# A change to a kernel

A Trainium2 kernel in Tile for eight cores. Each change is traced through the code before it is run; then its result is given, and at the end why.

## The inputs

From the reference program:

~~~python
D_MODEL = 2048
BATCH = 1
SEQ = 256
DEPTH = 1
HEAD_DIM = 128
A_HEADS = 4
A_WIDTH = A_HEADS * HEAD_DIM
A_BLOCK = 256
A_TOPK = 3
A_QCHUNK = 32
RPE_BUCKETS = 32
RPE_MAX_DIST = 128
B_HEADS = 4
B_DK = 128
B_DV = 256
B_KWIDTH = B_HEADS * B_DK
B_VWIDTH = B_HEADS * B_DV
B_LOWRANK = 16
B_GATE_NORM = 16.0
B_CHUNK = 64
C_GROUPS = 4
C_GROUP_DIM = 128
C_WIDTH = C_GROUPS * C_GROUP_DIM
C_CHUNK = 128
N_BRANCH = 3
D_FF = 4 * D_MODEL
EPS = 1e-6
NEG_INF = -1e30
IN_WIDTHS = (A_WIDTH, A_WIDTH, A_WIDTH, B_KWIDTH, B_KWIDTH, B_VWIDTH, B_VWIDTH, B_LOWRANK, C_WIDTH, C_WIDTH, D_MODEL, D_MODEL, D_MODEL)
IN_WIDTH = sum(IN_WIDTHS)
kernel_name = "hybrid_moba_gla_gmlp_block"
_first_inputs = setup_float32
_narrow_inputs = setup_float32
~~~

The reference program's inputs, by name, type and shape, before any split over the cores:

~~~text
x: bfloat16 [1, 256, 2048]
rpe_table: bfloat16 [32, 4]
norm1_g: bfloat16 [1, 2048]
w_in: bfloat16 [1, 2048, 11792]
q_norm_g: bfloat16 [1, 128]
k_norm_g: bfloat16 [1, 128]
gla_lr_w: bfloat16 [1, 16, 512]
gla_lr_b: bfloat16 [1, 512]
gla_out_g: bfloat16 [1, 256]
sg_ln_g: bfloat16 [1, 512]
sg_ln_b: bfloat16 [1, 512]
sg_w: bfloat16 [1, 4, 128, 128]
sg_b: bfloat16 [1, 4, 128]
w_br_a: bfloat16 [1, 512, 2048]
w_br_b: bfloat16 [1, 1024, 2048]
w_br_c: bfloat16 [1, 512, 2048]
w_o: bfloat16 [1, 2048, 2048]
norm2_g: bfloat16 [1, 2048]
w_ff1: bfloat16 [1, 2048, 8192]
w_ff2: bfloat16 [1, 8192, 2048]
~~~

## The kernel

This version passes the check below. Parts that the changes do not touch are left out, as marked.

~~~python
import contextlib
import math
import numpy as np
import concourse.bass as bass
from concourse import mybir
BF = mybir.dt.bfloat16
F32 = mybir.dt.float32
ACT = mybir.ActivationFunctionType
OP = mybir.AluOpType
AX = mybir.AxisListType
EPS = 1e-6
NEG = -1e30
GROUP = [list(range(8))]
C8 = ("core_a", "core_b", "hbm")
def input_shard_spec():
    return {
        "w_br_a": (None, None, C8),
        "w_br_b": (None, None, C8),
        "w_br_c": (None, None, C8),
        "w_o": (None, None, C8),
        "norm2_g": (None, C8),
        "w_ff1": (None, None, C8),
    }
# ... lines 24 to 36 left out
def kernel(tc, ins, outs):
    nc = tc.nc
    out = outs[0][0]
    w_in = ins["w_in"][0].rearrange("(k p) c -> p k c", p=128)
    c_basis = nc.inline_tensor(_bias_basis(), name="c_basis")
    scr = nc.dram_tensor("bias_scr", [2, 128, 512], BF)
    DEP = mybir.DependencyInfo(mybir.DependencyClass.Sync, mybir.DependencyReason.DATA)
    chain = []
    holds = []
    def load(dst, src, depth=4):
        d = nc.sync.dma_start(out=dst, in_=src)
        for w in holds:
            tc.add_manual_dep(d.ins, w, DEP, reason="load behind exchange")
        holds.clear()
        if len(chain) >= depth:
            tc.add_manual_dep(d.ins, chain[-depth], DEP, reason="bounded loads in flight")
        chain.append(d.ins.name)
    with contextlib.ExitStack() as st:
        st.enter_context(tc.manual_schedule(engines={mybir.EngineType.SP, mybir.EngineType.PE, mybir.EngineType.Activation, mybir.EngineType.DVE}))
        K = st.enter_context(tc.sbuf_pool(name="keep", bufs=1))
        PG = st.enter_context(tc.psum_pool(name="pg", bufs=2))
        PT = st.enter_context(tc.psum_pool(name="pt", bufs=2))
        PM = st.enter_context(tc.psum_pool(name="pm", bufs=4))
        def mmt(w=512):
            return PM.tile([128, 512], F32, name="mm")
        def gt_():
            return PG.tile([128, 512], F32, name="gg")
        def trt():
            return PT.tile([128, 8, 128], BF, name="tr")
        wbr = K.tile([128, 16, 256], BF, name="wbr")
        wo = K.tile([128, 16, 256], BF, name="wo")
        w1 = K.tile([128, 16, 1024], BF, name="w1")
        w2 = K.tile([128, 4, 2048], BF, name="w2")
        w2c = K.tile([128, 8, 4, 256], BF, name="w2c")
        gth = K.tile([128, 6, 256], BF, name="gth")
        ypay = K.tile([128, 512], BF, name="ypay")
        yall = K.tile([128, 8, 512], BF, name="yall")
        mpay = K.tile([128, 512], BF, name="mpay")
        mx_ = [K.tile([128, 2080], BF, name=f"mall{j}") for j in range(2)]
        mall = [m[:, 0:2048].rearrange("p (r c) -> p r c", r=8) for m in mx_]
        rr = [mx_[0][:].rearrange("p (r c) -> p r c", r=8), mall[1]]
        hpay = K.tile([128, 512], BF, name="hpay")
        hall = [K.tile([128, 8, 256], BF, name=f"hall{j}") for j in range(2)]
        aall = [w[:].rearrange("p (r a) b -> p r (a b)", r=8) for w in (wbr, wo)]
        fall = [yall[:, 4 * t:4 * t + 4, :].rearrange("p a (b c) -> p (a b) c", b=2) for t in range(2)]
        xo = K.tile([128, 2, 256], BF, name="xo")
        xoT = K.tile([128, 2, 256], F32, name="xoT")
        g2 = K.tile([128, 2], F32, name="g2")
        g2h = K.tile([128, 2], F32, name="g2h")
        hrow = K.tile([128, 2, 256], F32, name="hrow")
        ssq = K.tile([128, 2], F32, name="ssq")
        w1v = ins["w_ff1"][0].rearrange("(k p) c -> p k c", p=128)
        w2v = ins["w_ff2"][0].rearrange("(r m p) c -> p r m c", p=128, m=8)
        def load_w1(q):
            for b in range(4):
                load(w1[:, 4 * b:4 * b + 4, q * 256:(q + 1) * 256], w1v[:, 4 * b:4 * b + 4, q * 256:(q + 1) * 256])
        def load_w2r(m):
            for b in range(2):
                load(w2[:, m, b * 1024:(b + 1) * 1024], w2v[:, bass.ds(pid, 1), 4 + m, b * 1024:(b + 1) * 1024].rearrange("p r c -> p (r c)"), 3)
        def load_w2c(r):
            load(w2c[:, r], w2v[:, r, 0:4, bass.ds(pid * 256, 256)], 3)
        ident = K.tile([128, 128], BF, name="ident")
        g2b = K.tile([128, 2], BF, name="g2b")
        uT = K.tile([128, 256], F32, name="uT")
        identf = K.tile([128, 128], F32, name="identf")
        g1r = K.tile([16, 128], BF, name="g1r")
        tab4 = K.tile([33, 4], BF, name="tab4")
        basis = w1[0:33, 8, 0:512]
        x = w1[:, 0:4, :].rearrange("p (t a) b -> p t (a b)", t=2)
        xv = ins["x"][0].rearrange("(t p) d -> p t d", p=128)
        for c in range(4):
            load(x[:, :, c * 512:(c + 1) * 512], xv[:, :, c * 512:(c + 1) * 512])
            if c == 0:
                nc.sync.dma_start(out=g1r[:], in_=ins["norm1_g"][0, :].rearrange("(k p) -> k p", p=128))
        nc.scalar.dma_start(out=tab4[0:32, :], in_=ins["rpe_table"][:, :])
        warm = w2[:, 0, 0:512]
        nc.vector.memset(warm, 0.0)
        pid = nc.partition_id()
        mhalf = K.tile([128, 2], F32, name="mhalf")
        nc.vector.memset(mhalf[:], -0.5)
        def rsq(ap):
            nc.gpsimd.tensor_tensor(out=ap, in0=ap, in1=mhalf[:, 0:ap.shape[1]], op=OP.pow)
        ones = K.tile([128, 128], F32, name="ones")
        nc.gpsimd.memset(ones[:], 1.0)
        nc.gpsimd.affine_select(out=identf[:], in_=ones[:], pattern=[[-1, 128]], compare_op=OP.is_equal, fill=0.0, base=0, channel_multiplier=1)
        nc.vector.tensor_copy(ident[:], identf[:])
        nc.gpsimd.dma_start(out=basis, in_=c_basis[:, :])
        nc.vector.memset(tab4[32:33, :], 1.0)
        with tc.collective(replica_groups=GROUP, shared_outs=[yall[:], wbr[:], wo[:]] + [m[:] for m in mx_] + [m[:] for m in hall], sems=11) as cc:
            def post(tag, gate_full, gate_half):
                for b in range(4):
                    load(wo[:, 4 * b:4 * b + 4], ins["w_o"][0].rearrange("(k p) c -> p k c", p=128)[:, 4 * b:4 * b + 4])
                def ya(i, t):
                    return yall[:, 1 + 4 * (i // 2), (i % 2) * 256 + t * 128:(i % 2) * 256 + t * 128 + 128]
                def yb_(i, t):
                    return yall[:, 2 * (i // 2), (i % 2) * 256 + t * 128:(i % 2) * 256 + t * 128 + 128]
                def yc(g, t):
                    return yall[:, 3 + 4 * t, g * 128:(g + 1) * 128]
                with tc.sbuf_pool(name="mid" + tag, bufs=1, reuse_waits="tile") as M:
                    def merge(t):
                        acc = None
                        for gi, src, base, n in ((0, ya, 0, 4), (2, yc, 12, 4), (1, yb_, 4, 8)):
                            ps = mmt()
                            for j in range(2):
                                for k in range(n):
                                    nc.tensor.matmul(ps[:, j * 128:(j + 1) * 128], lhsT=wbr[:, base + k, j * 128:(j + 1) * 128], rhs=src(k, t), start=(k == 0), stop=(k == n - 1))
                            m = M.tile([128, 256], F32, name=f"m{gi}", bufs=2)
                            nc.vector.scalar_tensor_tensor(out=m[:], in0=gth[:, gi * 2 + t, :], scalar=1.0, in1=ps[:, 0:256], op0=OP.add, op1=OP.mult)
                            if acc is not None:
                                dst = mpay[:, t * 256:(t + 1) * 256] if gi == 1 else m[:]
                                last = nc.vector.tensor_tensor(out=dst, in0=acc[:], in1=m[:], op=OP.add)
                            acc = m
                        inc = cc.remote_dma_broadcast_einops(mall[t], mpay[:, t * 256:(t + 1) * 256], remote_sem=cc.sems[1 + t], repeat="R p f -> S p R f")
                        cc.wait_inc(cc.sems[1 + t], inc, acquire=[mall[t]])
                        return last
                    def project(t):
                        ps = mmt()
                        for j in range(2):
                            for k in range(16):
                                nc.tensor.matmul(ps[:, j * 128:(j + 1) * 128], lhsT=wo[:, k, j * 128:(j + 1) * 128], rhs=mall[t][:, k // 2, (k % 2) * 128:(k % 2) * 128 + 128], start=(k == 0), stop=(k == 15))
                        if t == 1:
                            nc.scalar.activation(out=uT[:], in_=ps[:, 0:256], func=ACT.Copy, scale=0.5)
                        for j in range(2):
                            last = nc.vector.scalar_tensor_tensor(out=hpay[:, t * 256 + j * 128:t * 256 + (j + 1) * 128], in0=ps[:, j * 128:(j + 1) * 128], scalar=g2h[:, j:j + 1], in1=xoT[:, j, t * 128:(t + 1) * 128], op0=OP.mult, op1=OP.add)
                        inc = cc.remote_dma_broadcast_einops(hall[t][:], hpay[:, t * 256:(t + 1) * 256], remote_sem=cc.sems[3 + t], repeat="R p f -> S p R f")
                        cc.wait_inc(cc.sems[3 + t], inc, acquire=[hall[t][:]])
                        return last
                    def rows(t):
                        ps = mmt()
                        for k in range(16):
                            nc.tensor.matmul(ps[:, 0:256], lhsT=mall[t][:, k // 2, (k % 2) * 128:(k % 2) * 128 + 128], rhs=wo[:, k, :], start=(k == 0), stop=(k == 15))
                        nc.vector.scalar_tensor_tensor(out=hrow[:, t, :], in0=ps[:, 0:256], scalar=0.5, in1=xo[:, t, :], op0=OP.mult, op1=OP.add)
                        hj = M.tile([128, 256], F32, name="hj")
                        nc.scalar.activation(out=hj[:], in_=hrow[:, t, :], func=ACT.Square, accum_out=ssq[:, t:t + 1])
                    gate_full(2, 1)
                    gate_half(1, 0)
                    m0 = merge(0)
                    gate_half(1, 1)
                    nc.vector.tensor_copy(g2[:], g2b[:])
                    nc.vector.tensor_scalar(out=g2h[:], in0=g2[:], scalar1=0.5, scalar2=None, op0=OP.mult)
                    pt = trt()
                    for i in range(2):
                        for j in range(2):
                            nc.tensor.transpose(pt[:, j * 2 + i, :], xo[:, i, j * 128:(j + 1) * 128], ident[:])
                    for j in range(2):
                        nc.vector.tensor_scalar(out=xoT[:, j, :], in0=pt[:, j * 2:j * 2 + 2, :].rearrange("p a b -> p (a b)"), scalar1=g2[:, j:j + 1], scalar2=None, op0=OP.mult)
                    merge(1)
                    load_w1(0)
                    holds.append(m0.ins.name)
                    load_w1(1)
                    h0 = project(0)
                    rows(0)
                    h1 = project(1)
                    holds.append(h0.ins.name)
                    load_w1(2)
                    holds.append(h1.ins.name)
                    load_w1(3)
                with tc.sbuf_pool(name="late" + tag, bufs=1, reuse_waits="tile") as L:
                    act = L.tile([128, 4, 256], BF, name="act")
                    apay = [L.tile([128, 512], BF, name=f"ap{t}") for t in range(2)]
                    pp = [L.tile([128, 8, 260 if t == 0 else 256], BF, name=f"pp{t}") for t in range(2)]
                    fpay = L.tile([128, 2, 256], BF, name="fpay")
                    tot = L.tile([128, 2], F32, name="tot")
                    st4 = L.tile([128, 4], BF, name="st4")
                    def stats():
                        ps = gt_()
                        for j in range(2):
                            nc.tensor.transpose(ps[:, j * 128:(j + 1) * 128], uT[:, j * 128:(j + 1) * 128], identf[:])
                        nc.vector.tensor_tensor(out=hrow[:, 1, :], in0=ps[:, 0:256], in1=xo[:, 1, :], op=OP.add)
                        hj = L.tile([128, 256], F32, name="hj")
                        nc.scalar.activation(out=hj[:], in_=hrow[:, 1, :], func=ACT.Square, accum_out=ssq[:, 1:2])
                        nc.vector.tensor_copy(st4[:, 0:2], ssq[:])
                        nc.vector.tensor_tensor(out=st4[:, 2:4], in0=ssq[:], in1=st4[:, 0:2], op=OP.subtract)
                        nc.vector.tensor_copy(pp[0][:, :, 256:260], st4[:].rearrange("p (o c) -> p o c", o=1).to_broadcast([128, 8, 4]))
                    def ffn1(hh, t):
                        for b in range(2):
# ... lines 213 to 217 left out
                            rl = L.tile([128, 2, 128], F32, name="rl", bufs=2)
# ... lines 219 to 224 left out
                        if hh == 0:
                            inc = cc.remote_dma_broadcast_einops(aall[t], apay[t][:], remote_sem=cc.sems[5 + t], repeat="R p f -> S p R f")
                            cc.wait_inc(cc.sems[5 + t], inc, acquire=[aall[t]])
                    for m in range(4):
                        load_w2r(m)
# ... lines 230 to 236 left out
                    red = [L.tile([128, 256], F32, name=f"red{t}") for t in range(2)]
                    for t in range(2):
# ... lines 239 to 249 left out
                        inc = cc.remote_dma_broadcast_einops(rr[t], pp[t][:], remote_sem=cc.sems[7 + t], rearrange="R p S f -> S p R f")
                        cc.wait_inc(cc.sems[7 + t], inc, acquire=[rr[t]])
                    tot4 = L.tile([128, 4], F32, name="tot4")
                    nc.vector.tensor_reduce(out=tot4[:], in_=rr[0][:, :, 256:260].rearrange("p r t -> p t r"), axis=AX.X, op=OP.add)
# ... lines 254 to 257 left out
                    for t in range(2):
# ... lines 259 to 265 left out
                        inc = cc.remote_dma_broadcast_einops(fall[t], fpay[:, t, :], remote_sem=cc.sems[9 + t], repeat="R p f -> S p R f")
                        cc.wait_inc(cc.sems[9 + t], inc, acquire=[fall[t]])
                        nc.sync.dma_start(out=ov[t], in_=fall[t])
            with tc.sbuf_pool(name="early", bufs=1) as E:
                xT = E.tile([128, 16, 256], BF, name="xT")
                wbuf = E.tile([128, 16, 1024], BF, name="wbuf")
                wg = E.tile([128, 3, 16, 256], BF, name="wg")
                rstd = E.tile([128, 2], F32, name="rstd")
                rbc = E.tile([128, 256], F32, name="rbc")
                ss4 = E.tile([128, 2, 2], F32, name="ss4")
                rb = E.tile([128, 2, 128], F32, name="rb")
                g1T = E.tile([128, 16], F32, name="g1T")
                def front(heat):
# ... lines 279 to 284 left out
                    def sq(h, i):
                        nc.scalar.activation(out=w2[:, 3, 1024:2048], in_=x[:, i, h * 1024:(h + 1) * 1024], func=ACT.Square, accum_out=ss4[:, i, h:h + 1])
                    for c in range(8):
                        if c % 2 == 0:
                            ps = trt()[:, 0:4, :]
                        else:
                            ps = PG.tile([128, 8, 128], BF, name="gg")[:, 0:4, :]
                        for kk in range(2):
                            for i in range(2):
                                nc.tensor.transpose(ps[:, kk * 2 + i, :], x[:, i, (2 * c + kk) * 128:(2 * c + kk + 1) * 128], ident[:])
                        for _ in range(1):
                            nc.tensor.matmul(wps[:, 0:128], lhsT=warm[:, 0:128], rhs=warm[:, 0:128], start=True, stop=True)
                        if c in (3, 6):
                            for kk in range(2):
                                nc.scalar.activation(out=xT[:, 2 * c + kk, :], in_=ps[:, 2 * kk:2 * kk + 2, :].rearrange("p a b -> p (a b)"), func=ACT.Copy, scale=g1T[:, 2 * c + kk:2 * c + kk + 1])
                        else:
                            nc.vector.tensor_tensor(out=xT[:, 2 * c:2 * c + 2, :], in0=ps.rearrange("p (k i) t -> p k (i t)", i=2), in1=g1T[:, 2 * c:2 * c + 2].rearrange("p (k o) -> p k o", o=1).to_broadcast([128, 2, 256]), op=OP.mult)
                        if c in (0, 4):
                            sq(0, c // 4)
                    sq(1, 0)
                    sq(1, 1)
                def finish_rstd():
                    nc.vector.tensor_tensor(out=rstd[:], in0=ss4[:, :, 0], in1=ss4[:, :, 1], op=OP.add)
                    nc.vector.tensor_scalar(out=rstd[:], in0=rstd[:], scalar1=1.0 / 2048, scalar2=EPS, op0=OP.mult, op1=OP.add)
                    rsq(rstd[:])
                    nc.vector.tensor_copy(rb[:], rstd[:].rearrange("p (i o) -> p i o", o=1).to_broadcast([128, 2, 128]))
                def rbc_mm():
                    psr = mmt()
                    for i in range(2):
                        nc.tensor.matmul(psr[:, i * 128:(i + 1) * 128], lhsT=rb[:, i, :], rhs=identf[:], start=True, stop=True)
                    return psr
                def rbc_ev(psr):
                    nc.vector.tensor_copy(rbc[:], psr[:, 0:256])
                def make_rbc():
                    rbc_ev(rbc_mm())
                def load_gates():
                    for gi in (0, 2, 1):
                        off = 5648 + 2048 * gi
                        for b in range(4):
                            load(wg[:, gi, 4 * b:4 * b + 4], w_in[:, 4 * b:4 * b + 4, bass.ds(pid * 256 + off, 256)], 4 if gi == 0 else 3)
                    load_wbr()
                    nc.sync.dma_start(out=xo[:], in_=xv[:, :, bass.ds(pid * 256, 256)])
                    nc.sync.dma_start(out=g2b[:], in_=ins["norm2_g"][0, :].rearrange("(j p) -> p j", p=128))
                def gate_mm(ps, gi, j):
                    for k in range(16):
                        nc.tensor.matmul(ps[:, 0:256], lhsT=wg[:, gi, k, j * 128:(j + 1) * 128], rhs=xT[:, k, :], start=(k == 0), stop=(k == 15))
                        yield
                def gate_ev(ps, gi, j):
                    gl = E.tile([128, 256], F32, name="gl", bufs=2)
                    nc.vector.tensor_tensor(out=gl[:], in0=ps[:, 0:256], in1=rbc[:], op=OP.mult)
                    nc.scalar.activation(out=gth[:, gi * 2:gi * 2 + 2, j * 128:(j + 1) * 128], in_=gl[:].rearrange("p (t c) -> p t c", t=2), func=ACT.Tanh, scale=0.5)
                def gate_full(gi, j):
                    ps = gt_()
                    for _ in gate_mm(ps, gi, j):
                        pass
                    gate_ev(ps, gi, j)
                def gate_half(gi, t):
                    ps = gt_()
                    ts = slice(t * 128, (t + 1) * 128)
                    for j in range(2):
                        for k in range(16):
                            nc.tensor.matmul(ps[:, j * 128:(j + 1) * 128], lhsT=wg[:, gi, k, j * 128:(j + 1) * 128], rhs=xT[:, k, ts], start=(k == 0), stop=(k == 15))
                    gl = E.tile([128, 256], F32, name="gl", bufs=2)
                    nc.vector.tensor_tensor(out=gl[:].rearrange("p (j t) -> p j t", j=2), in0=ps[:, 0:256].rearrange("p (j t) -> p j t", j=2), in1=rbc[:, ts].rearrange("p (o t) -> p o t", o=1).to_broadcast([128, 2, 128]), op=OP.mult)
                    nc.scalar.activation(out=gth[:, gi * 2 + t, :], in_=gl[:], func=ACT.Tanh, scale=0.5)
                def gate_seq():
                    seq = ((0, 0), (0, 1), (2, 0))
                    pg = [gt_() for _ in range(2)]
                    for n in range(2):
                        yield from gate_mm(pg[n], *seq[n])
                    for n in range(2):
                        gate_ev(pg[n], *seq[n])
                    pg.append(mmt())
                    yield from gate_mm(pg[2], *seq[2])
                    gate_ev(pg[2], *seq[2])
                def send_y():
                    inc = cc.remote_dma_broadcast_einops(yall[:], ypay[:], remote_sem=cc.sems[0], repeat="R p f -> S p R f")
                    cc.wait_inc(cc.sems[0], inc, acquire=[yall[:]])
                fill = []
                def pump(n=10 ** 6):
                    for _ in range(n):
                        if next(fill[0], 1) == 1:
                            break
                def start_gates():
                    fill[:] = [gate_seq()]
                def load_wbr():
                    for n, base, cnt in (("w_br_a", 0, 4), ("w_br_c", 12, 4), ("w_br_b", 4, 8)):
                        for b in range(cnt // 4):
                            load(wbr[:, base + 4 * b:base + 4 * b + 4], ins[n][0].rearrange("(k p) c -> p k c", p=128)[:, 4 * b:4 * b + 4])
                def arm_b(A):
# ... lines 375 to 378 left out
                    lrw = A.tile([16, 128], BF, name="lrw")
                    lrb16 = A.tile([128, 1], BF, name="lrb16")
                    ong = A.tile([128, 256], BF, name="ong")
# ... lines 382 to 394 left out
                    gm = A.tile([128, 2, 64], F32, name="gm")
                    nc.gpsimd.affine_select(out=gm[:].rearrange("p a b -> p (a b)"), in_=ones[:], pattern=[[1, 128]], compare_op=OP.is_ge, fill=0.0, base=0, channel_multiplier=-1)
                    nc.gpsimd.affine_select(out=gm[:, 1, :], in_=gm[:, 1, :], pattern=[[0, 64]], compare_op=OP.is_ge, fill=0.0, base=-64, channel_multiplier=1)
                    gmi = A.tile([128, 128], mybir.dt.uint32, name="gmi")
                    nc.gpsimd.tensor_copy(gmi[:], gm[:].rearrange("p a b -> p (a b)"))
                    rmask = A.tile([128, 4, 64], F32, name="rmask")
                    nc.gpsimd.memset(rmask[:], 1.0)
                    nc.gpsimd.memset(rmask[:, :, 0:1], 0.0)
                    qz = A.tile([128, 3, 128], BF, name="qz")
                    nc.gpsimd.memset(qz[:], 0.0)
                    a_sb = A.tile([128, 2, 128], BF, name="a_sb")
                    nc.gpsimd.memset(a_sb[:], 0.0)
                    lrb = A.tile([128, 1], F32, name="lrb")
                    hr = A.tile([128, 2], F32, name="hr")
# ... lines 409 to 412 left out
                    lrs = A.tile([128, 2, 16], BF, name="lrs")
                    v = A.tile([128, 2, 256], BF, name="v")
# ... lines 415 to 417 left out
                    def k_mm(k0, k1):
                        for k in range(k0, k1):
                            nc.tensor.matmul(pk[:, 0:256], lhsT=wk[:, k, :], rhs=xT[:, k, :], start=(k == 0), stop=(k == 15))
# ... lines 421 to 423 left out
                    lrT = A.tile([16, 2, 128], BF, name="lrT")
# ... lines 425 to 432 left out
                    az = A.tile([128, 256], F32, name="az")
                    mz = A.tile([128, 256], F32, name="mz")
# ... lines 435 to 439 left out
                    bc = A.tile([128, 256], F32, name="bc")
                    nc.vector.tensor_tensor_scan(out=bc[:], data0=rmask[:].rearrange("p a b -> p (a b)"), data1=mz[:], initial=0.0, op0=OP.mult, op1=OP.add)
                    ep = A.tile([128, 256], F32, name="ep")
                    en = A.tile([128, 256], F32, name="en")
                    ed = A.tile([128, 256], F32, name="ed")
                    epr = A.tile([128, 256], F32, name="epr")
# ... lines 446 to 451 left out
                    kinv = A.tile([128, 256], BF, name="kinv")
                    kend = A.tile([128, 256], BF, name="kend")
                    qd = A.tile([128, 256], BF, name="qd")
# ... lines 455 to 458 left out
                    nc.vector.tensor_tensor(out=epr[:], in0=ep[:], in1=rbc[:], op=OP.mult)
                    pq = mmt()
                    for k in range(16):
                        nc.tensor.matmul(pq[:, 0:256], lhsT=wq[:, k, :], rhs=xT[:, k, :], start=(k == 0), stop=(k == 15))
                    nc.vector.scalar_tensor_tensor(out=qd[:], in0=pq[:, 0:256], scalar=128 ** -0.5, in1=epr[:], op0=OP.mult, op1=OP.mult)
                    nc.gpsimd.tensor_copy(qz[:, 0, 64:128], qd[:, 64:128])
                    nc.gpsimd.tensor_copy(qz[:, 1, 0:64], qd[:, 128:192])
                    nc.gpsimd.tensor_copy(qz[:, 2, 64:128], qd[:, 192:256])
                    pr = [gt_() for _ in range(2)]
                    rs = A.tile([128, 2, 256], F32, name="rs")
                    rl = A.tile([128, 2, 256], F32, name="rl")
                    nc.vector.tensor_scalar(out=hr[:], in0=rstd[:], scalar1=0.5, scalar2=None, op0=OP.mult)
                    def r_mm(i, k0, k1):
                        for k in range(k0, k1):
                            nc.tensor.matmul(pr[i][:, 0:256], lhsT=xT[:, k, i * 128:(i + 1) * 128], rhs=wr[:, k, :], start=(k == 0), stop=(k == 15))
                    def r_ev(i):
                        nc.scalar.activation(out=rs[:, i, :], in_=pr[i][:, 0:256], func=ACT.Tanh, scale=hr[:, i:i + 1])
                        nc.vector.scalar_tensor_tensor(out=rl[:, i, :], in0=pr[i][:, 0:256], scalar=hr[:, i:i + 1], in1=ong[:], op0=OP.mult, op1=OP.mult)
                        nc.vector.scalar_tensor_tensor(out=rs[:, i, :], in0=rs[:, i, :], scalar=1.0, in1=rl[:, i, :], op0=OP.add, op1=OP.mult)
                    ptr = trt()
                    for i in range(2):
                        nc.tensor.transpose(ptr[:, i, :], kend[:, i * 128:(i + 1) * 128], ident[:])
                    kes = A.tile([128, 2, 128], BF, name="kes")
                    nc.vector.tensor_copy(kes[:], ptr[:, 0:2, :])
                    r_mm(0, 0, 4)
                    pa = mmt()
                    for i in range(2):
                        sl = slice(i * 128, (i + 1) * 128)
                        nc.tensor.matmul(pa[:, sl], lhsT=kinv[:, sl], rhs=qd[:, sl], start=True, stop=True)
                    for i in range(2):
                        nc.vector.copy_predicated(out=a_sb[:, i, :], mask=gmi[:], data=pa[:, i * 128:(i + 1) * 128])
                    S = [A.tile([128, 256], BF, name=f"S{c}") for c in range(3)]
                    pS = [mmt() for _ in range(3)]
                    for c in range(3):
                        ps = pS[c][:, 0:256]
                        r0 = (c % 2) * 64
                        nc.tensor.matmul(ps, lhsT=kes[r0:r0 + 64, c // 2, :], rhs=v[r0:r0 + 64, c // 2, :], start=True, stop=True)
                        if c == 0:
                            nc.vector.tensor_copy(S[0][:], ps)
                        else:
                            e = c * 64 + 63
                            nc.vector.scalar_tensor_tensor(out=S[c][:], in0=S[c - 1][:], scalar=ep[:, e:e + 1], in1=ps, op0=OP.mult, op1=OP.add)
                    r_mm(0, 4, 16)
                    oss = A.tile([128, 2], F32, name="oss")
                    yb = A.tile([128, 2, 256], BF, name="yb")
# ... lines 504 to 517 left out
                    def y_ev(i):
                        r_ev(i)
                        nc.vector.scalar_tensor_tensor(out=yb[:, i, :], in0=po[i][:, 0:256], scalar=oss[:, i:i + 1], in1=rs[:, i, :], op0=OP.mult, op1=OP.mult)
# ... lines 521 to 534 left out
                def arm_a(A):
# ... lines 536 to 538 left out
                    qg16 = A.tile([128, 2], BF, name="qg16")
# ... lines 540 to 546 left out
                    tabb = A.tile([33, 2, 128], BF, name="tabb")
                    nc.vector.tensor_copy(tabb[:], tab4[:, bass.ds(a * 2, 2)].rearrange("p (h o) -> p h o", o=1).to_broadcast([33, 2, 128]))
                    nc.scalar.preload_act_table_set("exp_and_others")
                    finish_rstd()
                    def rows(w, mid=None):
                        ps = [mmt() for _ in range(2)]
                        for k in range(16):
                            if k == 12 and mid is not None:
                                mid()
                            for i in range(2):
                                nc.tensor.matmul(ps[i][:, 0:256], lhsT=xT[:, k, i * 128:(i + 1) * 128], rhs=w[:, k, :], start=(k == 0), stop=(k == 15))
                        return ps
                    pq = rows(wq)
                    bias = A.tile([128, 2, 2, 256], BF, name="bias")
                    qkg = A.tile([128, 1], F32, name="qkg")
                    qgf = A.tile([128, 2], F32, name="qgf")
                    nc.vector.tensor_copy(qgf[:], qg16[:])
                    nc.vector.tensor_scalar(out=qkg[:], in0=qgf[:, 0:1], scalar1=qgf[:, 1:2], scalar2=128 ** -0.5, op0=OP.mult, op1=OP.mult)
                    r2 = A.tile([128, 2, 2], F32, name="r2")
                    r1 = A.tile([128, 2, 2], F32, name="r1")
# ... lines 567 to 569 left out
                    qkT = A.tile([128, 2, 2, 256], BF, name="qkT")
                    qs = A.tile([128, 2, 2, 2], F32, name="qs")
                    mh4 = A.tile([128, 4], F32, name="mh4")
                    nc.gpsimd.memset(mh4[:], -0.5)
                    def norm(qi, pq):
                        s3 = qs[:, qi]
                        s4 = s3.rearrange("p i h -> p (i h)")
                        for i in range(2):
                            for hh in range(2):
                                qj = A.tile([128, 128], F32, name="qj", bufs=2)
# ... lines 580 to 584 left out
                        qn = A.tile([128, 2, 2, 128], BF, name="qn", bufs=2)
# ... lines 586 to 588 left out
                    def flip(qi, qn):
                        pt = trt()
                        for hh in range(2):
                            for i in range(2):
                                nc.tensor.transpose(pt[:, hh * 2 + i, :], qn[:, i, hh, :], ident[:])
                        src = pt[:, 0:4, :].rearrange("p (h i) t -> p h (i t)", h=2)
                        if qi == 0:
                            nc.vector.tensor_scalar(out=qkT[:, 0], in0=src, scalar1=qkg[:], scalar2=None, op0=OP.mult)
                        else:
                            nc.scalar.copy(qkT[:, 1], src)
                    qn = norm(0, pq)
                    rrs = A.tile([128, 2, 512], BF, name="rrs")
# ... lines 601 to 610 left out
                    v = A.tile([128, 2, 256], BF, name="va")
# ... lines 612 to 614 left out
                    pT = A.tile([128, 2, 3, 128], BF, name="pT")
                    units = [(hh, i) for hh in range(2) for i in range(2)]
                    ps_ = {}
                    def score(u):
                        hh, i = units[u]
                        n = 128 * (i + 1)
                        pc = mmt()
                        nc.tensor.matmul(pc[:, 0:n], lhsT=qkT[:, 0, hh, i * 128:(i + 1) * 128], rhs=qkT[:, 1, hh, 0:n], start=True, stop=True)
                        ps_[u] = (pc, n, i, hh, A.tile([128, 256], F32, name="sc", bufs=4), A.tile([128, 2], F32, name="mx", bufs=4), A.tile([128, 256], BF, name="p", bufs=4))
                    def expo(u):
                        pc, n, i, hh, sc, mx, p = ps_[u]
                        nc.vector.tensor_tensor(out=sc[:, 0:n], in0=pc[:, 0:n], in1=bias[:, i, hh, 0:n], op=OP.add)
                        nc.vector.tensor_reduce(out=mx[:, 0:1], in_=sc[:, 0:n], axis=AX.X, op=OP.max, negate=True)
                        nc.scalar.activation(out=p[:, 0:n], in_=sc[:, 0:n], func=ACT.Exp, bias=mx[:, 0:1], accum_out=mx[:, 1:2])
                    def soft(u):
                        pc, n, i, hh, sc, mx, p = ps_[u]
                        nc.vector.reciprocal(out=mx[:, 1:2], in_=mx[:, 1:2])
                        nc.vector.tensor_scalar(out=p[:, 0:n], in0=p[:, 0:n], scalar1=mx[:, 1:2], scalar2=None, op0=OP.mult)
                    def flip_p(u):
                        pc, n, i, hh, sc, mx, p = ps_[u]
                        pt = trt()
                        for b in range(i + 1):
                            nc.tensor.transpose(pt[:, b, :], p[:, b * 128:(b + 1) * 128], ident[:])
                        nc.scalar.copy(pT[:, hh, i:2 * i + 1, :], pt[:, 0:i + 1, :])
                    def outp(hh):
                        py = mmt()
                        vs = slice(hh * 128, hh * 128 + 128)
                        nc.tensor.matmul(py[:, 0:128], lhsT=v[:, 0, vs], rhs=pT[:, hh, 0, :], start=True, stop=True)
                        nc.tensor.matmul(py[:, 128:256], lhsT=v[:, 0, vs], rhs=pT[:, hh, 1, :], start=True, stop=False)
                        nc.tensor.matmul(py[:, 128:256], lhsT=v[:, 1, vs], rhs=pT[:, hh, 2, :], start=False, stop=True)
                        return nc.vector.tensor_copy(ypay[:, hh * 256:(hh + 1) * 256], py[:, 0:256])
# ... lines 646 to 665 left out
                    outp(0)
                    flip_p(3)
                    pump(5)
                    last = outp(1)
                    send_y()
                    holds.append(last.ins.name)
                    pump()
                def arm_c(A):
                    chain.clear()
                    half = pid // 4
                    wv, wu = wbuf[:, :, 0:512], wbuf[:, :, 512:1024]
                    lng = A.tile([128, 512], BF, name="lng")
                    lnb = A.tile([128, 512], BF, name="lnb")
                    sgb = A.tile([128, 512], BF, name="sgb")
                    sgw = A.tile([128, 4, 128], BF, name="sgw")
                    for w, off in ((wv, 5136), (wu, 4624)):
                        for b in range(8):
                            load(w[:, 2 * b:2 * b + 2], w_in[:, 2 * b:2 * b + 2, off:off + 512])
                        if off == 5136:
                            nc.sync.dma_start(out=sgw[:], in_=ins["sg_w"][0].rearrange("g t s -> t g s"))
                            nc.sync.dma_start(out=lng[:], in_=ins["sg_ln_g"][0:1, :].to_broadcast([128, 512]))
                            nc.sync.dma_start(out=lnb[:], in_=ins["sg_ln_b"][0:1, :].to_broadcast([128, 512]))
                            nc.sync.dma_start(out=sgb[:], in_=ins["sg_b"].rearrange("o g t -> o (g t)").to_broadcast([128, 512]))
                    load_gates()
                    nc.scalar.preload_act_table_set("gelu_apprx_tanh_and_others")
                    xc = A.tile([128, 16, 128], BF, name="xc")
                    for b in range(4):
                        nc.vector.tensor_copy(xc[:, 4 * b:4 * b + 4], xT[:, 4 * b:4 * b + 4, bass.ds(half * 128, 128)])
                    finish_rstd()
                    rc = A.tile([128, 1], F32, name="rc")
                    nc.vector.tensor_copy(rc[:], rstd[:, bass.ds(half, 1)])
                    cm = A.tile([128, 128], F32, name="cm")
                    nc.gpsimd.affine_select(out=cm[:], in_=ones[:], pattern=[[1, 128]], compare_op=OP.is_ge, fill=0.0, base=0, channel_multiplier=-1)
                    cmi = A.tile([128, 128], mybir.dt.uint16, name="cmi")
                    nc.gpsimd.tensor_copy(cmi[:], cm[:])
                    wT = A.tile([128, 4, 128], BF, name="wT")
                    nc.gpsimd.memset(wT[:], 0.0)
                    pv = mmt()
                    for k in range(16):
                        nc.tensor.matmul(pv[:], lhsT=xc[:, k, :], rhs=wv[:, k, :], start=(k == 0), stop=(k == 15))
                    make_rbc()
                    rbcc = A.tile([128, 128], F32, name="rbcc")
                    nc.vector.tensor_copy(rbcc[:], rbc[:, bass.ds(half * 128, 128)])
                    pt = trt()
                    for g in range(4):
                        nc.tensor.transpose(pt[:, g, :], sgw[:, g, :], ident[:])
                    for g in range(4):
                        nc.vector.copy_predicated(out=wT[:, g, :], mask=cmi[:], data=pt[:, g, :])
                    gv = A.tile([128, 512], F32, name="gv")
                    mu = A.tile([128, 4], F32, name="mu")
                    nc.scalar.activation(out=gv[:], in_=pv[:], func=ACT.Gelu_apprx_tanh, scale=rc[:], accum_out=mu[:, 0:1])
                    nc.vector.tensor_scalar(out=mu[:, 1:2], in0=mu[:, 0:1], scalar1=-1.0 / 512, scalar2=None, op0=OP.mult)
                    gj = A.tile([128, 512], F32, name="gj")
                    nc.scalar.activation(out=gj[:], in_=gv[:], func=ACT.Square, bias=mu[:, 1:2], accum_out=mu[:, 2:3])
                    nc.vector.tensor_scalar(out=mu[:, 2:3], in0=mu[:, 2:3], scalar1=1.0 / 512, scalar2=EPS, op0=OP.mult, op1=OP.add)
                    rsq(mu[:, 2:3])
                    nc.vector.tensor_scalar(out=gv[:], in0=gv[:], scalar1=mu[:, 1:2], scalar2=mu[:, 2:3], op0=OP.add, op1=OP.mult)
                    nc.vector.tensor_tensor(out=gv[:], in0=gv[:], in1=lng[:], op=OP.mult)
                    vl = A.tile([128, 512], BF, name="vl")
                    nc.vector.tensor_tensor(out=vl[:], in0=gv[:], in1=lnb[:], op=OP.add)
                    pu = mmt()
                    for g in range(4):
                        for k in range(16):
                            nc.tensor.matmul(pu[:, g * 128:(g + 1) * 128], lhsT=wu[:, k, g * 128:(g + 1) * 128], rhs=xc[:, k, :], start=(k == 0), stop=(k == 15))
                    pm = mmt()
                    for g in range(4):
                        nc.tensor.matmul(pm[:, g * 128:(g + 1) * 128], lhsT=vl[:, g * 128:(g + 1) * 128], rhs=wT[:, g, :], start=True, stop=True)
                    ul = A.tile([128, 4, 128], F32, name="ul")
                    nc.vector.tensor_tensor(out=ul[:], in0=pu[:].rearrange("p (g t) -> p g t", g=4), in1=rbcc[:].rearrange("p (o t) -> p o t", o=1).to_broadcast([128, 4, 128]), op=OP.mult)
                    nc.scalar.activation(out=ul[:], in_=ul[:], func=ACT.Gelu_apprx_tanh)
                    mx = A.tile([128, 512], F32, name="mxc")
                    nc.vector.tensor_tensor(out=mx[:], in0=pm[:], in1=sgb[:], op=OP.add)
                    last = nc.vector.tensor_tensor(out=ypay[:], in0=mx[:], in1=ul[:].rearrange("p g t -> p (g t)"), op=OP.mult)
                    send_y()
                    holds.append(last.ins.name)
                    start_gates()
                    pump()
                with tc.If(pid % 2 == 0) as even:
                    with tc.sbuf_pool(name="armb", bufs=1, reuse_waits="tile") as A:
                        arm_b(A)
                    post("b", gate_full, gate_half)
                with even.Else():
                    front(0)
                    with tc.If(pid % 4 == 1) as isa:
                        with tc.sbuf_pool(name="arma", bufs=1, reuse_waits="tile") as A:
                            arm_a(A)
                        post("a", gate_full, gate_half)
                    with isa.Else():
                        with tc.sbuf_pool(name="armc", bufs=1, reuse_waits="tile") as A:
                            arm_c(A)
                        post("c", gate_full, gate_half)
~~~

## The check

Each version is built for the chip and then run in the instruction-level simulator with its race detector on. The run must end, and the outputs must be finite and agree with the reference within bounds. A version can fail by a data race, a semaphore race, a deadlock, NaN or inf, wrong values, a read of memory that it has not written, or a refusal by the build. The simulator fills memory that was never written with NaN and refuses most reads of bytes that still belong to an earlier tile. Tile gives a tile its slot at its first write; tiles of one tag take their slots in the order in which the code first writes them, while other ready work may be reordered; a deadlock over slots is found when the kernel is built.

## Change 1, to the kernel above

~~~diff
--- before.py
+++ after.py
@@ -92,11 +92,12 @@
                 load(w1[:, 4 * b:4 * b + 4, q * 256:(q + 1) * 256], w1v[:, 4 * b:4 * b + 4, q * 256:(q + 1) * 256])
         def load_w2r(m):
             for b in range(2):
-                load(w2[:, m, b * 1024:(b + 1) * 1024], w2v[:, bass.ds(pid, 1), 4 + m, b * 1024:(b + 1) * 1024].rearrange("p r c -> p (r c)"), 3)
+                load(w2[:, m, b * 1024:(b + 1) * 1024], w2v[:, bass.ds(pid, 1), 4 + m, b * 1024:(b + 1) * 1024].rearrange("p r c -> p (r c)"))
         def load_w2c(r):
-            load(w2c[:, r], w2v[:, r, 0:4, bass.ds(pid * 256, 256)], 3)
+            load(w2c[:, r], w2v[:, r, 0:4, bass.ds(pid * 256, 256)])
         ident = K.tile([128, 128], BF, name="ident")
         g2b = K.tile([128, 2], BF, name="g2b")
+        hello = K.tile([16, 8, 16], BF, name="hello")
         uT = K.tile([128, 256], F32, name="uT")
         identf = K.tile([128, 128], F32, name="identf")
         g1r = K.tile([16, 128], BF, name="g1r")
@@ -108,6 +109,7 @@
             load(x[:, :, c * 512:(c + 1) * 512], xv[:, :, c * 512:(c + 1) * 512])
             if c == 0:
                 nc.sync.dma_start(out=g1r[:], in_=ins["norm1_g"][0, :].rearrange("(k p) -> k p", p=128))
+        nc.scalar.dma_start(out=g2b[:], in_=ins["norm2_g"][0, :].rearrange("(j p) -> p j", p=128))
         nc.scalar.dma_start(out=tab4[0:32, :], in_=ins["rpe_table"][:, :])
         warm = w2[:, 0, 0:512]
         nc.vector.memset(warm, 0.0)
@@ -122,7 +124,9 @@
         nc.vector.tensor_copy(ident[:], identf[:])
         nc.gpsimd.dma_start(out=basis, in_=c_basis[:, :])
         nc.vector.memset(tab4[32:33, :], 1.0)
-        with tc.collective(replica_groups=GROUP, shared_outs=[yall[:], wbr[:], wo[:]] + [m[:] for m in mx_] + [m[:] for m in hall], sems=11) as cc:
+        with tc.collective(replica_groups=GROUP, shared_outs=[hello[:], yall[:], wbr[:], wo[:]] + [m[:] for m in mx_] + [m[:] for m in hall], sems=12) as cc:
+            inc = cc.remote_dma_broadcast_einops(hello[:], ident[0:16, 0:16], remote_sem=cc.sems[11], repeat="R p f -> S p R f")
+            cc.wait_inc(cc.sems[11], inc, acquire=[hello[:]])
             def post(tag, gate_full, gate_half):
                 for b in range(4):
                     load(wo[:, 4 * b:4 * b + 4], ins["w_o"][0].rearrange("(k p) c -> p k c", p=128)[:, 4 * b:4 * b + 4])
@@ -172,14 +176,6 @@
                     gate_half(1, 0)
                     m0 = merge(0)
                     gate_half(1, 1)
-                    nc.vector.tensor_copy(g2[:], g2b[:])
-                    nc.vector.tensor_scalar(out=g2h[:], in0=g2[:], scalar1=0.5, scalar2=None, op0=OP.mult)
-                    pt = trt()
-                    for i in range(2):
-                        for j in range(2):
-                            nc.tensor.transpose(pt[:, j * 2 + i, :], xo[:, i, j * 128:(j + 1) * 128], ident[:])
-                    for j in range(2):
-                        nc.vector.tensor_scalar(out=xoT[:, j, :], in0=pt[:, j * 2:j * 2 + 2, :].rearrange("p a b -> p (a b)"), scalar1=g2[:, j:j + 1], scalar2=None, op0=OP.mult)
                     merge(1)
                     load_w1(0)
                     holds.append(m0.ins.name)
@@ -303,6 +299,16 @@
                             sq(0, c // 4)
                     sq(1, 0)
                     sq(1, 1)
+                def own_x():
+                    nc.vector.tensor_copy(g2[:], g2b[:])
+                    nc.vector.tensor_scalar(out=g2h[:], in0=g2[:], scalar1=0.5, scalar2=None, op0=OP.mult)
+                    nc.gpsimd.tensor_copy(xo[:], x[:, :, bass.ds(pid * 256, 256)])
+                    pt = trt()
+                    for i in range(2):
+                        for j in range(2):
+                            nc.tensor.transpose(pt[:, j * 2 + i, :], xo[:, i, j * 128:(j + 1) * 128], ident[:])
+                    for j in range(2):
+                        nc.vector.tensor_scalar(out=xoT[:, j, :], in0=pt[:, j * 2:j * 2 + 2, :].rearrange("p a b -> p (a b)"), scalar1=g2[:, j:j + 1], scalar2=None, op0=OP.mult)
                 def finish_rstd():
                     nc.vector.tensor_tensor(out=rstd[:], in0=ss4[:, :, 0], in1=ss4[:, :, 1], op=OP.add)
                     nc.vector.tensor_scalar(out=rstd[:], in0=rstd[:], scalar1=1.0 / 2048, scalar2=EPS, op0=OP.mult, op1=OP.add)
@@ -321,10 +327,8 @@
                     for gi in (0, 2, 1):
                         off = 5648 + 2048 * gi
                         for b in range(4):
-                            load(wg[:, gi, 4 * b:4 * b + 4], w_in[:, 4 * b:4 * b + 4, bass.ds(pid * 256 + off, 256)], 4 if gi == 0 else 3)
+                            load(wg[:, gi, 4 * b:4 * b + 4], w_in[:, 4 * b:4 * b + 4, bass.ds(pid * 256 + off, 256)])
                     load_wbr()
-                    nc.sync.dma_start(out=xo[:], in_=xv[:, :, bass.ds(pid * 256, 256)])
-                    nc.sync.dma_start(out=g2b[:], in_=ins["norm2_g"][0, :].rearrange("(j p) -> p j", p=128))
                 def gate_mm(ps, gi, j):
                     for k in range(16):
                         nc.tensor.matmul(ps[:, 0:256], lhsT=wg[:, gi, k, j * 128:(j + 1) * 128], rhs=xT[:, k, :], start=(k == 0), stop=(k == 15))
@@ -475,6 +479,7 @@
                         nc.scalar.activation(out=rs[:, i, :], in_=pr[i][:, 0:256], func=ACT.Tanh, scale=hr[:, i:i + 1])
                         nc.vector.scalar_tensor_tensor(out=rl[:, i, :], in0=pr[i][:, 0:256], scalar=hr[:, i:i + 1], in1=ong[:], op0=OP.mult, op1=OP.mult)
                         nc.vector.scalar_tensor_tensor(out=rs[:, i, :], in0=rs[:, i, :], scalar=1.0, in1=rl[:, i, :], op0=OP.add, op1=OP.mult)
+                    own_x()
                     ptr = trt()
                     for i in range(2):
                         nc.tensor.transpose(ptr[:, i, :], kend[:, i * 128:(i + 1) * 128], ident[:])
@@ -669,23 +674,26 @@
                     last = outp(1)
                     send_y()
                     holds.append(last.ins.name)
+                    own_x()
                     pump()
                 def arm_c(A):
                     chain.clear()
                     half = pid // 4
                     wv, wu = wbuf[:, :, 0:512], wbuf[:, :, 512:1024]
-                    lng = A.tile([128, 512], BF, name="lng")
-                    lnb = A.tile([128, 512], BF, name="lnb")
-                    sgb = A.tile([128, 512], BF, name="sgb")
+                    lng = gt_()
+                    lnb = gt_()
+                    cst = A.tile([1, 3, 512], BF, name="cst")
+                    one1 = A.tile([1, 128], BF, name="one1")
+                    nc.vector.memset(one1[:], 1.0)
                     sgw = A.tile([128, 4, 128], BF, name="sgw")
                     for w, off in ((wv, 5136), (wu, 4624)):
                         for b in range(8):
                             load(w[:, 2 * b:2 * b + 2], w_in[:, 2 * b:2 * b + 2, off:off + 512])
                         if off == 5136:
                             nc.sync.dma_start(out=sgw[:], in_=ins["sg_w"][0].rearrange("g t s -> t g s"))
-                            nc.sync.dma_start(out=lng[:], in_=ins["sg_ln_g"][0:1, :].to_broadcast([128, 512]))
-                            nc.sync.dma_start(out=lnb[:], in_=ins["sg_ln_b"][0:1, :].to_broadcast([128, 512]))
-                            nc.sync.dma_start(out=sgb[:], in_=ins["sg_b"].rearrange("o g t -> o (g t)").to_broadcast([128, 512]))
+                            nc.sync.dma_start(out=cst[:, 0, :], in_=ins["sg_ln_g"][0:1, :])
+                            nc.sync.dma_start(out=cst[:, 1, :], in_=ins["sg_ln_b"][0:1, :])
+                            nc.sync.dma_start(out=cst[:, 2, :], in_=ins["sg_b"].rearrange("o g t -> o (g t)"))
                     load_gates()
                     nc.scalar.preload_act_table_set("gelu_apprx_tanh_and_others")
                     xc = A.tile([128, 16, 128], BF, name="xc")
@@ -704,6 +712,9 @@
                     for k in range(16):
                         nc.tensor.matmul(pv[:], lhsT=xc[:, k, :], rhs=wv[:, k, :], start=(k == 0), stop=(k == 15))
                     make_rbc()
+                    sgb = mmt()
+                    for n, z in enumerate((lng, lnb, sgb)):
+                        nc.tensor.matmul(z[:], lhsT=one1[:], rhs=cst[:, n, :], start=True, stop=True)
                     rbcc = A.tile([128, 128], F32, name="rbcc")
                     nc.vector.tensor_copy(rbcc[:], rbc[:, bass.ds(half * 128, 128)])
                     pt = trt()
@@ -723,6 +734,7 @@
                     nc.vector.tensor_tensor(out=gv[:], in0=gv[:], in1=lng[:], op=OP.mult)
                     vl = A.tile([128, 512], BF, name="vl")
                     nc.vector.tensor_tensor(out=vl[:], in0=gv[:], in1=lnb[:], op=OP.add)
+                    own_x()
                     pu = mmt()
                     for g in range(4):
                         for k in range(16):
@@ -734,7 +746,8 @@
                     nc.vector.tensor_tensor(out=ul[:], in0=pu[:].rearrange("p (g t) -> p g t", g=4), in1=rbcc[:].rearrange("p (o t) -> p o t", o=1).to_broadcast([128, 4, 128]), op=OP.mult)
                     nc.scalar.activation(out=ul[:], in_=ul[:], func=ACT.Gelu_apprx_tanh)
                     mx = A.tile([128, 512], F32, name="mxc")
-                    nc.vector.tensor_tensor(out=mx[:], in0=pm[:], in1=sgb[:], op=OP.add)
+                    nc.vector.tensor_copy(mx[:], pm[:])
+                    nc.vector.tensor_tensor(out=mx[:], in0=mx[:], in1=sgb[:], op=OP.add)
                     last = nc.vector.tensor_tensor(out=ypay[:], in0=mx[:], in1=ul[:].rearrange("p g t -> p (g t)"), op=OP.mult)
                     send_y()
                     holds.append(last.ins.name)
~~~

### Trace

**Step 1. The hunks in order.**
- `load_w2r`, `load_w2c` and the gate loads drop their depth of 3 and take the default 4.
- New `hello` [16, 8, 16] BF in `keep`. The `g2b` load moves to the scalar queue, ahead of the branches.
- The collective gets `hello` in `shared_outs`, `sems=12`, a broadcast of `ident[0:16, 0:16]` on `cc.sems[11]`, and its `wait_inc`.
- `post` loses the `g2`, `g2h` and `xoT` block. New `own_x` holds it and fills `xo` by a GpSimd copy from `x`. `load_gates` loses the `xo` and `g2b` DMAs.
- `own_x()` is called in arm_b before `ptr`, in arm_a after `send_y()`, and in arm_c before `pu`.
- arm_c: `lng` and `lnb` become `gt_()` tiles and `sgb` an `mmt()` tile, filled by K=1 matmuls from `cst` and `one1`. `pm` is copied to `mx` before `sgb` is added.

**Step 2. Load depth.** `if len(chain) >= depth` ties a load to `chain[-4]` where it was `chain[-3]`. Does a data order rest on the smaller depth? Destinations are distinct slices: `w2[:, m, ...]` for m 0..3, `w2c[:, r]` for r 0..7, and `wg[:, gi, 4b:4b+4]`. The sharper order, behind the exchanges, comes from `holds`, which is untouched. Tile still orders a load into `w2[:, 0]` after the matmuls that read `warm`, and into `w2[:, 3]` after the `sq` scratch writes. arm_c clears `chain` at its start, so names from arm_b do not leak into it. arm_a's opening lines are left out and unaltered, as is arm_b's part. The added dependence only looks one entry further back in the same list.

**Step 3. `hello`.** The source is `ident`, written by `nc.vector.tensor_copy(ident[:], identf[:])` before the call and never written again. The destination is [16, 8, 16], eight slots of 16 by 16, the same form as `yall` [128, 8, 512] fed from `ypay` [128, 512]. Does `sems[11]` collide? The others used are 0, 1+t, 3+t, 5+t, 7+t, 9+t, so 0 to 10; 11 is fresh and `sems=12` includes it. One broadcast feeds it, and one wait consumes it.
Could the wait hang? Every core runs these lines before `tc.If(pid % 2 == 0)`, and the only data the send reads is `ident`, not any peer's data. No circular wait between cores follows. No line reads `hello`, so its contents cannot affect an output. Whether the builder accepts a 16-partition remote source is not printed. The Trainium skill allows tiles of fewer than 128 partitions, and its 16-row DMA example completes.

**Step 4. SBUF total.** Rounding each tile to 32 bytes, `keep` with `hello` is 120,896: the three weight tiles and `wbr`/`wo` 81,920; `gth`, `ypay`, `yall`, `mpay`, `mx_`, `hpay`, `hall` 30,848; the rest 8,128. `early` is 65,536 for `xT`, `wbuf`, `wg`, plus 2,176 for `rbc`, `rb` and small ones, plus 2,048 for `gl`: 69,760. Together that is 190,656.
arm_c: `sgw` 1,024, `cst` 3,072, `one1` 256, `xc` 4,096, `rc` to `rbcc` 2,336, `gv`, `mu`, `gj`, `vl` 5,152, `ul` and `mxc` 4,096, giving 20,032 and a total of 210,688. arm_b's printed tiles sum to 21,696, total 212,352. The SBUF page of the Trainium skill leaves about 208 KiB, so about 500 bytes remain in arm_b. Lines of arm_b are left out, so this holds for printed tiles; `hello` adds just 256.

**Step 5. Who writes `xo`, `xoT`, `g2h`, `g2b` before they are read?** `rows`, `project` and `stats` read the first three in `post`, and `own_x` reads `g2b`. Each `post` follows its own arm, and all three arms call `own_x()`. `g2b` is loaded before the branches. No printed reader of `xo` lies before an `own_x`.

**Step 6. Is `x` still intact at `own_x`?** `x = w1[:, 0:4, :]`, 8 KiB per partition, seen as [128, 2, 2048]. Printed writers of `w1` are the four `x` loads, the `basis` load in row 8, and `load_w1`, which is called after `merge(1)` in `post`. All own_x calls come earlier in code, and both names are views of one tile, so Tile makes the DMA of `load_w1(0)` wait for the GpSimd read. Left-out lines of arm_a cannot be checked for a write to `w1`. The slice runs from 0 for core 0 to 1792..2047 for core 7, inside 2048. It yields the same elements as `xv[:, :, bass.ds(pid * 256, 256)]`. Both operands are SBUF, so the PSUM prohibition for GpSimd is respected.

**Step 7. Engine order around `own_x`.** The chain is Pool copy, PE transposes, DVE `xoT`. In arm_b the Pool's `qz` copies need `qd` from an earlier DVE instruction; the `own_x` copy needs only `x`. PE transposes wait for Pool, and DVE's `xoT` waits for PE; nothing on the Pool side needs a later DVE instruction. In arm_a four transposes fall between matmuls of `gate_seq`, but they write a `pt` bank, so the open gate group's written-bits in another bank survive. In arm_c they sit between `wT`'s transposes and `pu`. The `pt` pool has two slots; `own_x`'s tile is freed by its two DVE reads, and these depend on nothing later. No cycle.

**Step 8. `lng` and `lnb` in PSUM.** Each is [128, 512] F32, 2 KiB, one bank. Tag `gg` has two slots and both go to them. Is another `gg` tile wanted while they live? After `front`, the next is in `gate_seq`, started after the last `ypay` write. `lng` is last read by the `gv` multiply and `lnb` by the `vl` add, before that point. The PE reaches no gate matmul first, so the slots come free.

**Step 9. `mm` slots.** First writes run `pv`, `psr`, `sgb`, `pu`, `pm`: four slots. `pm`, the fifth, takes a slot after `pv` (read by Gelu) or `psr` (read by `rbc_ev`) is done. Neither read waits on `pm`; Gelu needs `pv` and `rc`. Then `gate_seq` wants a sixth while `sgb`, `pu`, `pm` may live: one slot remains, and the DVE reads that free the others precede it anyway.

**Step 10. The K=1 matmuls.** lhsT [1, 128], rhs [1, 512], both BF at partition 0, output 512 columns, `start=True`. `one1` is memset; `cst` rows 0, 1, 2 are each loaded whole. 1.0 times a bf16 value into fp32 is exact, and every partition receives the row the old broadcast gave.

**Step 11. Two PSUM inputs.** VectorE may take one tensor input from PSUM. `gv` with `lng`, and `gv` with `lnb`, have one each. `pm` with `sgb` would have two; `nc.vector.tensor_copy(mx[:], pm[:])` moves one to SBUF first.

**Step 12. Weighing.** The riskiest new access is the late GpSimd read of `x` inside `w1`; the position of `load_w1(0)` after `merge(1)` closes it. What stays open is the small remote send's acceptance and the roughly 500 bytes in arm_b. No printed line yields a fault, so a pass is forecast, with a build refusal as the main alternative.

Verdict before the run: it passes the check (chance of passing: 80 in 100).

### Result

The version passed the check.

## Why change 1 passed

A near version read memory that it had not written, or went out of bounds:

~~~text
concourse.bass_interp.WorkerFailure: Worker process crashed during simulation: 8 (exit code 1)
Worker 8 raised RuntimeError: Attempt to read data for psum tensor gg_2560 (id: 129) accessed memory that's potentially conflicting with
- gg_1402 (line 287, id: 70)
~~~

From that version to this one:

~~~diff
--- before.py
+++ after.py
@@ -713,4 +713,7 @@
                         nc.tensor.matmul(pv[:], lhsT=xc[:, k, :], rhs=wv[:, k, :], start=(k == 0), stop=(k == 15))
                     make_rbc()
+                    sgb = mmt()
+                    for n, z in enumerate((lng, lnb, sgb)):
+                        nc.tensor.matmul(z[:], lhsT=one1[:], rhs=cst[:, n, :], start=True, stop=True)
                     rbcc = A.tile([128, 128], F32, name="rbcc")
                     nc.vector.tensor_copy(rbcc[:], rbc[:, bass.ds(half * 128, 128)])
@@ -732,7 +735,4 @@
                     vl = A.tile([128, 512], BF, name="vl")
                     nc.vector.tensor_tensor(out=vl[:], in0=gv[:], in1=lnb[:], op=OP.add)
-                    sgb = mmt()
-                    for n, z in enumerate((lng, lnb, sgb)):
-                        nc.tensor.matmul(z[:], lhsT=one1[:], rhs=cst[:, n, :], start=True, stop=True)
                     own_x()
                     pu = mmt()
~~~

The weakest place is the order of fill and read for `lng` and `lnb`. `lng = gt_()` and `lnb = gt_()` only name PSUM tiles. By the stated rule a tile takes its slot at its first write, which here is `nc.tensor.matmul(z[:], lhsT=one1[:], rhs=cst[:, n, :], start=True, stop=True)`.

That loop stands just after `make_rbc()`, before `in1=lng[:]` and `in1=lnb[:]` in the two DVE instructions that finish `vl`. So each matmul is the earlier access in code, and Tile makes the read wait for it.

The near version held the same loop after the `vl` line. Both reads then came before any write. The message says that a read of `gg_2560` met bytes potentially in conflict with `gg_1402`. `gg_2560` is likely `lng`, whose multiply comes first, and `gg_1402` likely a transpose tile of `front`, which uses the same tag. `sgb` was not exposed: its only read, into `mx`, follows both positions of the loop.

The order rule comes from the code and the stated rule on slots, and the message shows its breach. The kernel before the change had `lng` and `lnb` as SBUF tiles filled by DMA ahead of the reads. What a chip would return for the near version was not run; the code suggests stale bank contents.

The trace in hindsight. The forecast was right, but the deciding order was not closed in words. Steps 8 and 10 settle the slot lifetime and the filled values; neither states that the matmul loop comes before the `gv` and `vl` reads, and step 12 calls the read of `x` riskiest.

Step 3 is false in "One broadcast feeds it, and one wait consumes it": eight senders each push 2, 16 in all, and `wait_inc` executes nothing; with no reader of `hello`, only the kernel's end waits.

The space sums of step 4 recount correctly: 212,352 and about 500 left for printed tiles. The pass settles its open doubts for the build and simulator: the small send is accepted and arm_b fits. Steps 4 and 6 leave hidden lines open.

To carry over. When constants move from DMA-filled SBUF tiles to PSUM tiles filled by matmul, find the filling instruction of each and check that it stands before that tile's first read in code, not merely that the slot is free and the values are right.
